# A change to a kernel

A Trainium2 kernel in Tile for eight cores. Each change is traced through the code before it is run; then its result is given, and at the end why.

## The inputs

From the reference program:

~~~python
D_MODEL = 1024
BATCH = 1
SEQ = 512
DEPTH = 1
GRID_W = 64
CTX_LEN = 256
HEAD_DIM = 64
ROPE_THETA = 10000.0
NORM_EPS = 1e-6
Q_BLOCK = 128
DIFF_HEADS = 4
DIFF_V_DIM = 2 * HEAD_DIM
DIFF_WIDTH = DIFF_HEADS * DIFF_V_DIM
GQA_Q_HEADS = 8
GQA_KV_HEADS = 2
GQA_GROUP = GQA_Q_HEADS // GQA_KV_HEADS
GQA_WIDTH = GQA_Q_HEADS * HEAD_DIM
MIX_WIDTH = DIFF_WIDTH + GQA_WIDTH
GQA_KV_WIDTH = GQA_KV_HEADS * HEAD_DIM
IN_COLS = 3 * DIFF_WIDTH + GQA_WIDTH + 2 * GQA_KV_WIDTH
_IN_SPLITS = (DIFF_WIDTH, 2 * DIFF_WIDTH, 3 * DIFF_WIDTH,
              3 * DIFF_WIDTH + GQA_WIDTH, 3 * DIFF_WIDTH + GQA_WIDTH + GQA_KV_WIDTH)
PEER_HEADS = 8
PEER_N_KEYS = 128
PEER_N_EXPERTS = PEER_N_KEYS * PEER_N_KEYS
PEER_QUERY_DIM = 256
PEER_HALF = PEER_QUERY_DIM // 2
PEER_TOPK = 16
PEER_CHUNK = 128
kernel_name = "hymba_diffattn_gqa_peer_dit"
_drawn_inputs = setup_float32
def setup_float32(seed: int = 0) -> dict:
    key = jax.random.key(0)
    ks = jax.random.split(key, 24)
    D = D_MODEL
    nrm = lambda k, shape, s: jax.random.normal(k, shape, jnp.float32) * s
    return {
        "x": nrm(ks[0], (BATCH, SEQ, D), 1.0),
        "c": nrm(ks[1], (BATCH, D), 1.0),
        "ctx": nrm(ks[2], (BATCH, CTX_LEN, D), 1.0),
        "c_ctx": nrm(ks[3], (D,), 1.0),
        "w_mod": nrm(ks[4], (DEPTH, D, 6 * D), 0.5 * D ** -0.5),
        "b_mod": nrm(ks[5], (DEPTH, 6 * D), 0.01),
        "norm1_g": 1.0 + nrm(ks[6], (DEPTH, D), 0.02),
        "norm2_g": 1.0 + nrm(ks[7], (DEPTH, D), 0.02),
        "w_in": nrm(ks[8], (DEPTH, D, IN_COLS), D ** -0.5),
        "w_out": nrm(ks[9], (DEPTH, MIX_WIDTH, D), MIX_WIDTH ** -0.5),
        "diff_lq1": nrm(ks[10], (DEPTH, HEAD_DIM), 0.1),
        "diff_lk1": nrm(ks[11], (DEPTH, HEAD_DIM), 0.1),
        "diff_lq2": nrm(ks[12], (DEPTH, HEAD_DIM), 0.1),
        "diff_lk2": nrm(ks[13], (DEPTH, HEAD_DIM), 0.1),
        "diff_subln_g": 1.0 + nrm(ks[14], (DEPTH, DIFF_V_DIM), 0.02),
        "gqa_q_norm_g": 1.0 + nrm(ks[15], (DEPTH, HEAD_DIM), 0.02),
        "gqa_k_norm_g": 1.0 + nrm(ks[16], (DEPTH, HEAD_DIM), 0.02),
        "peer_wq": nrm(ks[17], (DEPTH, D, PEER_HEADS * PEER_QUERY_DIM), D ** -0.5),
        "peer_subkeys": nrm(ks[18], (DEPTH, PEER_HEADS, 2, PEER_N_KEYS, PEER_HALF), PEER_HALF ** -0.5),
        "peer_u": nrm(ks[19], (DEPTH, PEER_N_EXPERTS, D), D ** -0.5),
        "peer_v": nrm(ks[20], (DEPTH, PEER_N_EXPERTS, D), (PEER_HEADS * PEER_TOPK) ** -0.5),
        "final_norm_g": 1.0 + nrm(ks[21], (D,), 0.02),
    }
def setup_float32(seed=0):
    import zlib
    import numpy as np
    out = dict(_drawn_inputs(seed))
    spreads = {}
    factors = {'b_mod': 5.908,
     'norm1_g': 8.0,
     'norm2_g': 8.0,
     'diff_lq1': 8.0,
     'diff_lq2': 4.989,
     'diff_subln_g': 8.0,
     'gqa_q_norm_g': 8.0,
     'gqa_k_norm_g': 8.0,
     'peer_wq': 3.715,
     'peer_subkeys': 3.704,
     'peer_u': 4.157,
     'peer_v': 3.704,
     'final_norm_g': 2.743}
    for name, (base, spread) in spreads.items():
        noise = np.random.default_rng([zlib.crc32(name.encode()), seed]).standard_normal(out[name].shape)
        drawn = base * np.exp(spread * noise) if base else spread * noise
        out[name] = __import__('jax').numpy.asarray(drawn.astype(out[name].dtype))
    for name, factor in factors.items():
        out[name] = (out[name] * factor).astype(out[name].dtype)
    return out
def setup_inputs():
    return {k: jnp.asarray(v).astype(jnp.bfloat16) for k, v in setup_float32(0).items()}
~~~

## The kernel

This version passes the check below. Parts that the changes do not touch are left out, as marked.

~~~python
import contextlib
import math
import ml_dtypes
import numpy as np
import concourse.bass as bass
from concourse import mybir
BF = mybir.dt.bfloat16
F16 = mybir.dt.float16
F32 = mybir.dt.float32
U32 = mybir.dt.uint32
I32 = mybir.dt.int32
AF = mybir.ActivationFunctionType
OP = mybir.AluOpType
AX = mybir.AxisListType
EPS = 1e-6
LIMIT = 172032
KEEP = ("x1T", "h2", "gfr", "qT", "wq")
def input_shard_spec():
    eight = ("core_a", "core_b", "hbm")
    return {
        "peer_wq": (None, None, eight),
        "peer_subkeys": (None, eight, None, None, None),
        "peer_u": (None, eight, None),
        "peer_v": (None, eight, None),
    }
def _rope_tables():
    half = 16
    freqs = 10000.0 ** (-np.arange(half, dtype=np.float32) / half)
    n = np.arange(512)
    rows, cols = n // 64, n % 64
    cos = np.zeros((512, 64), np.float32)
    sin = np.zeros((512, 64), np.float32)
    for axis, pos in enumerate((rows, cols)):
        ang = pos.astype(np.float32)[:, None] * freqs[None, :].astype(np.float32)
        c, s = np.cos(ang), np.sin(ang)
# ... lines 36 to 41 left out
def kernel(tc, ins, outs):
    nc = tc.nc
    V, S, P, T, SY = nc.vector, nc.scalar, nc.gpsimd, nc.tensor, nc.sync
# ... lines 45 to 55 left out
    iota = np.tile(np.arange(128, dtype=np.float32), (128, 1))
    iota16 = np.tile(np.repeat(np.arange(16, dtype=np.float32), 16), (128, 1))
# ... lines 58 to 62 left out
    with contextlib.ExitStack() as st:
# ... lines 64 to 67 left out
        def bank(shape, dt, name, tag="b"):
            return ps.tile(shape, dt, name=name, tag=tag, bufs=2)
        def bank2(name):
            return ps.tile([128, 1024], F32, name=name, tag="s2", bufs=2)
        held, freed = [], []
        def big(shape, dt, name):
            size = -(-int(np.prod(shape[1:])) * mybir.dt.size(dt) // 32) * 32
            if size <= 600 or name in KEEP:
                return fx.tile(shape, dt, name=name)
            spots = {0, LIMIT - size} | {b for _, b, _ in held} | {a - size for a, _, _ in held if a >= size}
            spots |= {e for pair in freed for e in pair}
            best = None
            for lo in spots:
                hi = lo + size
                if hi > LIMIT or any(a < hi and lo < b for a, b, _ in held):
                    continue
                age = max([n + 1 for n, (a, b) in enumerate(freed) if a < hi and lo < b], default=0)
                key = (age, lo if size > 2100 else -lo, lo)
                if best is None or key < best:
                    best = key
            assert best is not None, (name, size, sorted(held))
            lo = best[2]
            held.append((lo, lo + size, name))
            return cp.tile(shape, dt, name=name, offset=lo)
        def done(*names):
            for n in names:
                for h in [x for x in held if x[2] == n]:
                    held.remove(h)
                    freed.append(h[:2])
# ... lines 97 to 106 left out
        sem = list(cc.sems)
        def send(dst, src, i, **kw):
            inc = cc.remote_dma_broadcast_einops(dst, src, remote_sem=sem[i], **kw)
            cc.wait_inc(sem[i], inc, acquire=[dst])
        ms = tc.manual_schedule()
# ... lines 112 to 115 left out
        S.dma_start(out=rows[0:8, :], in_=ins["c"][0].rearrange("(k p) -> k p", p=128))
        S.dma_start(out=rows[8:16, :], in_=ins["c_ctx"][:].rearrange("(k p) -> k p", p=128))
        bcst_t = big([128, 1536], BF, "bcst_t")
        SY.dma_start(out=bcst_t[:, 0:128], in_=bcst_d[:, 0:128])
        wm1 = big([128, 8, 256], BF, "wm1")
        SY.dma_start(out=wm1[:], in_=ins["w_mod"][0].rearrange("(k p) n -> p k n", p=128)[:, :, bass.ds(pid * 256, 256)])
# ... lines 122 to 126 left out
        SY.dma_start(out=rows[64:72, :], in_=ins["norm1_g"][0].rearrange("(k p) -> k p", p=128))
        idb = bcst_t[:, 0:128]
        iofx = bcst_t[:, 128:384].rearrange("p (a k) -> p a k", a=16)
        rselb = bcst_t[:, 384:1408].rearrange("p (g f) -> p g f", g=8)
        ones = big([128, 128], BF, "ones")
        P.memset(ones[:], 1.0)
        epst = big([128, 1], F32, "epst")
        P.memset(epst[:], EPS)
        QL = big([128, 4, 2, 128], F16, "QL")
        P.memset(QL[:], 0.0)
        def rsqrt_mean(dst, src, n):
            S.activation(dst, src, AF.Ln, scale=1.0 / n, bias=epst[: dst.shape[0], :])
            S.activation(dst, dst, AF.Exp, scale=-0.5)
        rp = bank([128, 16], BF, "rp")
        T.transpose(rp[:], rows[0:16, :], idb[0:16, 0:16])
        cols = big([128, 81], F32, "cols")
        sg = big([128, 16], F32, "sg")
# ... lines 144 to 148 left out
        CV = big([128, 8, 2, 2], F16, "CV")
# ... lines 150 to 153 left out
        for j in range(2):
            for k in range(8):
                for h in range(2):
                    T.matmul(mps[:, j * 2 : j * 2 + 2], lhsT=wm1[:, k, j * 128 : (j + 1) * 128], rhs=CV[:, k, h, :],
                             start=(k == 0 and h == 0), stop=(k == 7 and h == 1))
        mine1 = big([128, 4], F32, "mine1")
        V.tensor_copy(mine1[:], mps[:])
# ... lines 161 to 168 left out
        idh = big([128, 128], F16, "idh")
        V.tensor_copy(idh[:], idb)
        rope = big([128, 2, 4, 64], F32, "rope")
        SY.dma_start(out=rope[:], in_=rope_d[:, :].rearrange("p (a q d) -> p a q d", a=2, q=4))
# ... lines 173 to 183 left out
        lamv = big([128, 4, 64], BF, "lamv")
        for i, n in enumerate(("diff_lq1", "diff_lk1", "diff_lq2", "diff_lk2")):
            SY.dma_start(out=lamv[:, i, :], in_=ins[n][0].partition_broadcast(128))
        xo = big([64, 1024], BF, "xo")
# ... lines 188 to 198 left out
        SY.dma_start(out=cst_t[:], in_=cst_d[:, :])
        SY.dma_start(out=bcst_t[:, 128:1536], in_=bcst_d[:, 128:1536])
        idf = cst_t[:, 0:128]
        blk8 = cst_t[:, 128:256]
        fgr = big([8, 128], BF, "fgr")
        SY.dma_start(out=fgr[:], in_=ins["final_norm_g"][:].rearrange("(k p) -> k p", p=128))
        xT = big([128, 8, 768], BF, "xT")
        ss = big([128, 6], F32, "ss")
        rs = big([128, 6], F32, "rs")
        def sq(q):
            junk = wk.tile([128, 1024], BF, name="junk", bufs=1)
            S.activation(junk[:], xn[q // 2][:, q % 2, :], AF.Square, accum_out=ss[:, q : q + 1])
        def xtrans(q):
            xp = bank([128, 8, 128], BF, "xp", tag="u")
            for k in range(8):
                T.transpose(xp[:, k, :], xn[q // 2][:, q % 2, k * 128 : (k + 1) * 128], idb)
            V.tensor_copy(xT[:, :, q * 128 : (q + 1) * 128], xp[:])
        for q in range(3):
            xtrans(q)
            sq(q)
        rp2 = bank([128, 72], BF, "rp2")
        T.transpose(rp2[:], rows[0:72, :], idb[0:72, 0:72])
        V.tensor_copy(cols[:, 16:72], rp2[:, 16:72])
        bm = cols[:, 16:64]
# ... lines 223 to 225 left out
        A = big([128, 8, 2], F32, "A")
        AH = big([128, 8, 2], F32, "AH")
        AL = big([128, 8, 2], F32, "AL")
        B = big([128, 8, 2], F32, "B")
        SH = big([128, 8, 2, 2], F16, "SH")
        bc2 = lambda t: t.unsqueeze(2).to_broadcast([128, 8, 2])
        V.tensor_add(A[:], M1[:, 8:16, :], bc2(bm[:, 8:16]))
        V.tensor_add(B[:], M1[:, 0:8, :], bc2(bm[:, 0:8]))
# ... lines 234 to 240 left out
        FH = [big([128, 8, 128], F16, f"FH{i}") for i in range(3)]
        FL = [big([128, 8, 128], F16, f"FL{i}") for i in range(3)]
        FV = [big([128, 8, 192], F16, f"FV{i}") for i in range(2)]
        def fold(i, c0, w, lo_acts):
            for k in range(8):
                V.tensor_scalar_mul(FH[i][:, k, :], wi[:, k, c0 : c0 + 128], AH[:, k, w : w + 1])
                if k in lo_acts:
                    S.activation(FL[i][:, k, :], wi[:, k, c0 : c0 + 128], AF.Copy, scale=AL[:, k, w : w + 1])
                else:
                    V.tensor_scalar_mul(FL[i][:, k, :], wi[:, k, c0 : c0 + 128], AL[:, k, w : w + 1])
        xtrans(3)
# ... lines 252 to 262 left out
        def shift(c0, c1):
            for k in range(8):
                T.matmul(shp[:, c0:c1], lhsT=SH[:, k, :, :].rearrange("p w h -> p (w h)"), rhs=wi[:, k, c0:c1], start=(k == 0), stop=(k == 7))
            S.copy(shw[:, 0, c0:c1], shp[:, c0:c1])
            V.tensor_sub(shw[:, 1, c0:c1], shp[:, c0:c1], shw[:, 0, c0:c1])
        def spread(dst, parts):
            for w, c0, c1, o in parts:
                for a in range(2):
                    T.matmul(dst[:, o : o + c1 - c0], lhsT=selt[:, w * 128 : (w + 1) * 128], rhs=shw[:, a, c0:c1], start=(a == 0), stop=(a == 1))
        CT = big([128, 2, 4, 2, 64], F32, "CT")
        ST = big([128, 2, 4, 2, 64], F32, "ST")
# ... lines 274 to 280 left out
        for g in (1, 0):
# ... lines 282 to 284 left out
            P.tensor_copy(ST[:, g, :, 0, :], rope[:, 1, :, :])
            P.tensor_mul(CT[:, g, :, 1, :], rope[:, 0, :, :], gkf[:, 0, g : g + 1, :].to_broadcast([128, 4, 64]))
            P.tensor_mul(ST[:, g, :, 1, :], rope[:, 1, :, :], gkf[:, 1, g : g + 1, :].to_broadcast([128, 4, 64]))
            if g == 1:
                for w in (1, 0):
                    P.tensor_mul(FV[w][:], wi[:, :, 256:448], A[:, :, w].unsqueeze(2).to_broadcast([128, 8, 192]))
        done("xn0", "xn1", "xn2", "rope")
        Y = big([128, 2, 4, 2, 64], F32, "Y")
        Yc = big([128, 2, 2, 64], F32, "Yc")
        VV = big([128, 6, 192], F16, "VV")
        ssg = big([128, 10], F32, "ssg")
        rsg = big([128, 10], F32, "rsg")
        Z = big([128, 2, 4, 2, 64], F32, "Z")
        t2 = big([128, 2, 4, 2, 64], F32, "t2")
        sqc = big([128, 2, 64], F32, "sqc")
        QH = big([128, 4, 2, 2, 64], F16, "QH")
        KN = big([128, 6, 2, 2, 64], F16, "KN")
        KT = [big([128, 768], F16, f"KT{hd}") for hd in range(2)]
        QHT = [big([128, 2, 512], F16, f"QT{hd}") for hd in range(2)]
        two_k, two_q = bank2("two_k"), bank2("two_q")
        PKx, PKc = two_k[:, 0:512], two_k[:, 512:768]
        PQ = two_q[:, 0:512]
        PV = [two_q[:, 512:896], None, None]
        def project(dst, q, parts):
            for n_, W_ in enumerate(parts):
                for k in range(8):
                    T.matmul(dst, lhsT=xT[:, k, q * 128 : (q + 1) * 128], rhs=W_[:, k, :],
                             start=(n_ == 0 and k == 0), stop=(n_ == len(parts) - 1 and k == 7))
        fh = lambda t: t.rearrange("p h d -> p (h d)")
        def split_k(sl, Zk):
            S.copy(KN[:, sl, :, 0, :], Zk)
            V.tensor_sub(KN[:, sl, :, 1, :], Zk, KN[:, sl, :, 0, :])
        def trans_k(lo, n):
            for hd in range(2):
                kp = bank([128, n * 128], F16, "kp", tag="u")
                for j in range(n):
                    T.transpose(kp[:, j * 128 : (j + 1) * 128], KN[:, lo + j, hd, :, :].rearrange("p a d -> p (a d)"), idh[:])
                (S.copy if hd == 0 else V.tensor_copy)(KT[hd][:, lo * 128 : (lo + n) * 128], kp[:])
        def split_q(sl):
            zf = Z[:, 0, sl, :, :].rearrange("p q h d -> p (q h) d")
            qh = QH[:, sl, :, :, :].rearrange("p q h a d -> p (q h) a d")
            S.copy(qh, zf.unsqueeze(2).to_broadcast([128, zf.shape[1], 2, 64]))
            V.tensor_sub(QL[:, sl, :, 0:64], Z[:, 0, sl, :, :], QH[:, sl, :, 0, :])
        def trans_q(a):
            for hd in range(2):
                qp = bank([128, 2, 256], F16, "qp", tag="u")
                for j in range(2):
                    T.transpose(qp[:, 0, j * 128 : (j + 1) * 128], QH[:, 2 * a + j, hd, :, :].rearrange("p a d -> p (a d)"), idh[:])
                    T.transpose(qp[:, 1, j * 128 : (j + 1) * 128], QL[:, 2 * a + j, hd, :], idh[:])
                (S.copy if hd == 0 else V.tensor_copy)(QHT[hd][:, :, a * 256 : (a + 1) * 256], qp[:])
        def rope_side(g, sl, o):
            n = sl.stop - sl.start
            f = lambda t: t[:, g, sl, :, :].rearrange("p q h d -> p (q h d)")
            hv = lambda t: f(t).rearrange("p (a h i) -> p a h i", h=2, i=16)
            sqx = wk.tile([128, 4, 64], F32, name="sqx", bufs=1)
# ... lines 340 to 346 left out
            Zg = Z[:, g, sl, 1, :]
            V.tensor_mul(Zg, Zg, rsg[:, o : o + n].unsqueeze(2).to_broadcast([128, n, 64]))
        shift(0, 128)
        for q in range(2):
            project(PKc[:, q * 128 : (q + 1) * 128], q, (FH[1], FL[1]))
        sk = bank([128, 256], F32, "sk")
        spread(sk, ((0, 0, 128, 0), (1, 0, 128, 128)))
        S.copy(shb_k[:].rearrange("p w n -> p (w n)"), sk[:])
        fold(2, 128, 0, (1, 3, 5, 7))
        for q in range(4):
# ... lines 357 to 366 left out
        for q in range(4):
            project(PQ[:, q * 128 : (q + 1) * 128], 2 + q, (FH[2], FL[2]))
            if q == 0:
                spread(sv, ((0, 128, 448, 0), (1, 256, 448, 320)))
                S.copy(shb_v[:], sv[:])
        for j in range(2):
            V.scalar_tensor_tensor(Yc[:, j, 1, :], Yc[:, j, 1, :], rsg[:, 8 + j : 9 + j], gkf[:, 0, 1, :], op0=OP.mult, op1=OP.mult)
# ... lines 374 to 376 left out
        def project_v(t):
            if t % 2 == 0 and t:
                PV[t // 2] = bank([128, 384], F32, "pv")
            project(PV[t // 2][:, (t % 2) * 192 : (t % 2 + 1) * 192], t, (FV[1 if t < 2 else 0],))
        def evac_v(t):
            o = 320 if t < 2 else 128
            V.scalar_tensor_tensor(VV[:, t, :], PV[t // 2][:, (t % 2) * 192 : (t % 2 + 1) * 192], rs[:, t : t + 1],
                                   shb_v[:, o : o + 192], op0=OP.mult, op1=OP.add)
# ... lines 385 to 403 left out
        def score(u):
            hd, q = u % 2, u // 2
            sp = bank2("sp")
            for a in range(2):
                lq = QHT[hd][:, a, q * 128 : (q + 1) * 128]
                T.matmul(sp[:, 0:512], lhsT=lq, rhs=KT[hd][:, 0:512], start=(a == 0), stop=(a == 1))
                T.matmul(sp[:, 512:768], lhsT=lq, rhs=KT[hd][:, 512:768], start=(a == 0), stop=(a == 1))
            nm = wk.tile([128, 1], F32, name="nm", bufs=4)
            V.tensor_reduce(nm[:], sp[:, 0:768], axis=AX.X, op=OP.max, negate=True)
            sm = wk.tile([128, 1], F32, name="sm", bufs=4)
            S.activation(pts[u % 4][:], sp[:, 0:768], AF.Exp, bias=nm[:], accum_out=sm[:])
            st_[u] = sm
        def ptrans(u):
            pt, pT = pts[u % 4], pTs[u % 3]
            pp = bank([128, 768], F16, "pp", tag="u")
            for kt in range(6):
                T.transpose(pp[:, kt * 128 : (kt + 1) * 128], pt[:, kt * 128 : (kt + 1) * 128], idh[:])
            V.tensor_copy(pT[:, 0:512], pp[:, 0:512])
            S.copy(pT[:, 512:768], pp[:, 512:768])
            V.reciprocal(st_[u][:], st_[u][:])
        def values(u):
            hd, q = u % 2, u // 2
            c0, c1 = (0, 128) if hd == 0 else (128, 192)
            op_ = bank([128, 128], F32, "op_")
            for kt in range(6):
                T.matmul(op_[:, 0 : c1 - c0], lhsT=pTs[u % 3][:, kt * 128 : (kt + 1) * 128], rhs=VV[:, kt, c0:c1], start=(kt == 0), stop=(kt == 5))
            S.activation(osb[:, q, c0:c1], op_[:, 0 : c1 - c0], AF.Copy, scale=st_[u][:])
        mps2 = None
        def mod2_part(j):
            for k in range(8):
                for h in range(2):
                    T.matmul(mps2[:, j : j + 1], lhsT=wm2[:, k, j * 128 : (j + 1) * 128], rhs=CV[:, k, h, 0:1],
                             start=(k == 0 and h == 0), stop=(k == 7 and h == 1))
        score(0)
        score(1)
        trans_q(1)
        for t in range(3):
            evac_v(t)
        score(2)
        ptrans(0)
        for t in range(3, 6):
            evac_v(t)
        score(3)
        ptrans(1)
        values(0)
        for u in range(4, 8):
            score(u)
            ptrans(u - 2)
            values(u - 3)
        for u in (6, 7):
            ptrans(u)
            values(u - 1)
        values(7)
        send(oR[:], osb[:].rearrange("p q d -> p (q d)"), 2, rearrange="R (S p) f -> S (R p) f")
        mps2 = bank([128, 4], F32, "mps2")
        for j in range(4):
            mod2_part(j)
        mine2 = big([128, 4], F32, "mine2")
        V.tensor_copy(mine2[:], mps2[:])
        send(mod2[:], mine2[:], 1, repeat="R p f -> S p R f")
        done("KN", "QH", "QL", "KT0", "KT1", "QT0", "QT1", "VV", "pt0", "pt1", "pt2", "pt3", "pT0", "pT1", "pT2")
        done("CT", "ST", "Y", "Yc", "Z", "t2", "sqc", "gkf", "shb_k", "shb_v", "wm2")
        u_src = ins["peer_u"][0].rearrange("(i p) d -> p i d", p=128)
        uT, uns = [], []
        def u_load(c, after=None):
            uT.append(big([128, 8, 256], BF, f"uT{c}"))
            uns.append(big([128, 2, 1024], BF, f"un{c}"))
            if after is not None:
                P.tensor_copy(uns[c][:, 0, 0:1], after)
            SY.dma_start(out=uns[c][:], in_=u_src[:, c * 2 : c * 2 + 2, :])
        def u_trans(i, eng, tag="u"):
            up = bank([128, 8, 128], BF, "up", tag=tag)
            for k in range(8):
                T.transpose(up[:, k, :], uns[i // 2][:, i % 2, k * 128 : (k + 1) * 128], idb)
            eng(uT[i // 2][:, :, (i % 2) * 128 : (i % 2 + 1) * 128], up[:])
            if i % 2 == 1:
                done(f"un{i // 2}")
        for c in range(4):
            u_load(c)
        rp3 = bank([128, 81], BF, "rp3")
        T.transpose(rp3[:], rows[0:81, :], idb[0:81, 0:81])
        V.tensor_copy(cols[:, 72:81], rp3[:, 72:81])
        n2 = cols[:, 72:80]
        sub = cols[:, 80:81]
        lpr = big([128, 2, 64], F32, "lpr")
        lv = lamv[:].rearrange("p (a b) d -> p a b d", b=2)
        V.tensor_mul(lpr[:], lv[:, :, 0, :], lv[:, :, 1, :])
        ls = big([128, 2], F32, "ls")
        V.tensor_reduce(ls[:], lpr[:], axis=AX.X, op=OP.add)
        S.activation(ls[:], ls[:], AF.Exp)
        nlam = big([128, 1], F32, "nlam")
        lam_init = 0.8 - 0.6 * math.exp(0.0)
        V.tensor_sub(nlam[:], ls[:, 1:2], ls[:, 0:1])
        V.tensor_scalar_add(nlam[:], nlam[:], -lam_init)
        subg = big([128, 1], F32, "subg")
        V.tensor_scalar_mul(subg[:], sub, 1.0 - lam_init)
        xoT = big([128, 8, 64], BF, "xoT")
        xop = bank([128, 8, 64], BF, "xop")
        for k in range(8):
            T.transpose(xop[:, k, :], xo[:, k * 128 : (k + 1) * 128], idb[0:64, 0:64])
        V.tensor_copy(xoT[:], xop[:])
        m2 = big([128, 32], F32, "m2")
        V.tensor_add(m2[:], mod2[:].rearrange("p r f -> p (r f)"), bm[:, 16:48])
        g1, B2, g2 = m2[:, 0:8], m2[:, 8:16], m2[:, 24:32]
        A2 = big([128, 8], F32, "A2")
        V.scalar_tensor_tensor(A2[:], m2[:, 16:24], 1.0, n2, op0=OP.add, op1=OP.mult)
        skT = big([128, 2, 128], BF, "skT")
        skp = bank([128, 2, 128], BF, "skp")
        for a in range(2):
            T.transpose(skp[:, a, :], skn[:, a, :], idb)
        V.tensor_copy(skT[:], skp[:])
        u_trans(0, S.copy)
        oRv = oR[:].rearrange("p (q d) -> p q d", q=4)
        dp = bank([128, 4, 128], F16, "dp")
        gp = bank([128, 4, 64], F32, "gp")
        idv = idh[:].rearrange("p (r s t) -> p r s t", r=4, s=2)
        for q in range(4):
            T.transpose(dp[:, q, :], oRv[:, q, 0:128], idh[:])
        for s in range(2):
            for q in range(4):
                T.matmul(gp[s * 64 : (s + 1) * 64, q, :], lhsT=oRv[:, q, 128:192], rhs=idv[:, :, s, :], start=True, stop=True)
        dpv = dp[:].rearrange("p q (h s t) -> p q h s t", h=4, s=2)
        OT = big([128, 8, 4, 16], F16, "OT")
        nl1 = big([128, 4, 4, 16], F32, "nl1")
        V.tensor_scalar_mul(nl1[:].rearrange("p h q t -> p q h t"), dpv[:, :, :, 1, :], nlam[:])
        od = big([128, 4, 4, 16], F32, "od")
        V.tensor_add(od[:].rearrange("p h q t -> p q h t"), nl1[:].rearrange("p h q t -> p q h t"), dpv[:, :, :, 0, :])
        S.copy(OT[:, 4:8, :, :].rearrange("p r q t -> p q r t"), gp[:].rearrange("p q (r t) -> p q r t", r=4))
        sqd = big([128, 256], BF, "sqd")
        odf = od[:].rearrange("p h q t -> p (h q t)")
        V.tensor_mul(sqd[:], odf, odf)
        dsp = bank([128, 256], F32, "dsp")
        T.matmul(dsp[:], lhsT=ones[:], rhs=sqd[:], start=True, stop=True)
        xps_ = bank([128, 8, 64], F32, "xps_")
        def out_proj(dt, kk, first, last):
            T.matmul(xps_[:, dt, :], lhsT=wo[:, kk, dt * 128 : (dt + 1) * 128], rhs=OT[:, kk, :, :].rearrange("p q t -> p (q t)"),
                     start=first, stop=last)
        u_trans(1, V.tensor_copy)
        for c in range(4, 8):
            u_load(c, od[:, 0, 0, 0:1])
        rsd = big([128, 256], F32, "rsd")
        rsqrt_mean(rsd[:], dsp[:], 128)
        V.scalar_tensor_tensor(OT[:, 0:4, :, :].rearrange("p h q t -> p (h q t)"), odf, subg[:],
                               rsd[:], op0=OP.mult, op1=OP.mult)
        for dt in range(8):
            for kk in (4, 5, 6, 7, 0, 1, 2, 3):
                out_proj(dt, kk, kk == 4, kk == 3)
        u_trans(2, S.copy)
        x1T = big([128, 8, 64], F32, "x1T")
        sq1 = big([128, 8, 64], BF, "sq1")
        xa = big([128, 8, 64], F32, "xa")
        halves = [slice(0, 4), slice(4, 8)]
        for hs in halves:
            V.tensor_mul(x1T[:, hs, :], xps_[:, hs, :], g1[:, hs].unsqueeze(2).to_broadcast([128, 4, 64]))
            V.tensor_add(x1T[:, hs, :], x1T[:, hs, :], xoT[:, hs, :])
            S.activation(sq1[:, hs, :], x1T[:, hs, :], AF.Square)
        V.tensor_mul(xa[:], x1T[:], A2[:].unsqueeze(2).to_broadcast([128, 8, 64]))
        s1p = bank([128, 64], F32, "s1p")
        for k in range(8):
            T.matmul(s1p[:], lhsT=ones[:], rhs=sq1[:, k, :], start=(k == 0), stop=(k == 7))
        rs2 = big([128, 64], F32, "rs2")
        rsqrt_mean(rs2[:], s1p[:], 1024)
        V.tensor_mul(xa[:], xa[:], rs2[:].unsqueeze(1).to_broadcast([128, 8, 64]))
        h2 = big([128, 8, 64], F16, "h2")
        V.tensor_add(h2[:], xa[:], B2.unsqueeze(2).to_broadcast([128, 8, 64]))
        done("wo", "osb", "xoT", "OT", "nl1", "od", "sqd", "rsd", "sq1", "xa", "xo")
        send(hT[:], h2[:].rearrange("p k t -> p (k t)"), 3, repeat="R p f -> S p R f")
        iox = big([128, 128, 16], BF, "iox")
        P.tensor_copy(iox[:], bcst_t[:, 1408:1536].unsqueeze(2).to_broadcast([128, 128, 16]))
        ebase = big([128, 16], F32, "ebase")
        P.memset(ebase[:], math.e)
        act = big([128, 4, 16, 128], BF, "act")
        x1g = big([128, 4, 128], F32, "x1g")
        xpg = bank([128, 4, 128], F32, "xpg")
        xst = big([128, 4, 16, 8], F32, "xst")
        P.tensor_copy(xst[:], x1T[:].rearrange("p g (q t) -> p q t g", q=4))
        for q in range(4):
            T.transpose(xpg[:, q, :], xst[:, q, :, :].rearrange("p t g -> p (t g)"), idf)
        V.tensor_copy(x1g[:], xpg[:])
        fgp = bank([128, 8], BF, "fgp")
        T.transpose(fgp[:], fgr[:], idb[0:8, 0:8])
        fgc = big([128, 8], F32, "fgc")
        V.tensor_copy(fgc[:], fgp[:])
        gfr = big([128, 2, 128], F32, "gfr")
        gfp = bank([128, 2, 128], F32, "gfp")
        for a, src in enumerate((g2, fgc[:])):
            rep = big([128, 16, 8], F32, f"rep{a}")
            P.tensor_copy(rep[:], src.unsqueeze(1).to_broadcast([128, 16, 8]))
            T.transpose(gfp[:, a, :], rep[:].rearrange("p t g -> p (t g)"), idf)
        V.tensor_copy(gfr[:], gfp[:])
        for i in range(3, 7):
            u_trans(i, S.copy if i % 2 == 0 else V.tensor_copy)
        def hk(k):
            return hT[:, :, k * 64 : (k + 1) * 64]
        qT = big([128, 2, 4, 8, 16], F16, "qT")
        for a in range(2):
            qp_ = bank([128, 8, 4, 16], F32, "qp_")
            for k in range(8):
                T.matmul(qp_[:], lhsT=wq[:, k, a * 128 : (a + 1) * 128], rhs=hk(k), start=(k == 0), stop=(k == 7))
            (S.copy if a else V.tensor_copy)(qT[:, a, :, :, :].rearrange("p q r t -> p r q t"), qp_[:])
        scs, parts = {}, {}
        def route_scores(q):
            sc = bank([128, 2, 128], F32, "sc")
            for a in range(2):
                T.matmul(sc[:, a, :], lhsT=qT[:, a, q, :, :].rearrange("p r t -> p (r t)"), rhs=skT[:, a, :], start=True, stop=True)
            scs[q] = sc
        def route_top(q):
            sc = scs[q]
            v16 = wk.tile([128, 2, 16], F32, name="v16")
            ix = wk.tile([128, 2, 16], U32, name="ix")
            for a in range(2):
                w1 = wk.tile([128, 128], F32, name="w1")
                V.max(v16[:, a, 0:8], sc[:, a, :])
                V.max_index(ix[:, a, 0:8], v16[:, a, 0:8], sc[:, a, :])
                V.match_replace(w1[:], in_to_replace=v16[:, a, 0:8], in_values=sc[:, a, :], imm_value=-3e38)
                V.max(v16[:, a, 8:16], w1[:])
                V.max_index(ix[:, a, 8:16], v16[:, a, 8:16], w1[:])
            ixf = wk.tile([128, 2, 16], BF, name="ixf")
            V.tensor_copy(ixf[:], ix[:])
            cand = wk.tile([128, 16, 16], F32, name="cand")
            V.tensor_tensor(cand[:], v16[:, 0, :].unsqueeze(2).to_broadcast([128, 16, 16]),
                            v16[:, 1, :].unsqueeze(1).to_broadcast([128, 16, 16]), op=OP.add)
            cf = cand[:].rearrange("p a b -> p (a b)")
            best = wk.tile([128, 16], F32, name="best")
            pos = wk.tile([128, 16], U32, name="pos")
            w2 = wk.tile([128, 256], F32, name="w2")
            V.max(best[:, 0:8], cf)
            V.max_index(pos[:, 0:8], best[:, 0:8], cf)
            V.match_replace(w2[:], in_to_replace=best[:, 0:8], in_values=cf, imm_value=-3e38)
            V.max(best[:, 8:16], w2[:])
            V.max_index(pos[:, 8:16], best[:, 8:16], w2[:])
            ex = wk.tile([128, 16], F32, name="ex")
            zs = wk.tile([128, 1], F32, name="zs")
            V.tensor_scalar(ex[:], best[:], best[:, 0:1], None, op0=OP.subtract)
            P.tensor_tensor(ex[:], ebase[:], ex[:], op=OP.pow)
            ab = wk.tile([128, 2, 16], U32, name="ab")
            V.tensor_scalar(ab[:, 0, :], pos[:], 4, None, op0=OP.logical_shift_right)
            V.tensor_scalar(ab[:, 1, :], pos[:], 15, None, op0=OP.bitwise_and)
            abf = wk.tile([128, 2, 16], BF, name="abf")
            V.tensor_copy(abf[:], ab[:])
            ct = wk.tile([128, 3, 16], BF, name="ct")
            eq = wk.tile([128, 2, 16, 16], BF, name="eq")
            V.tensor_tensor(eq[:], abf[:].unsqueeze(2).to_broadcast([128, 2, 16, 16]),
                            iofx.unsqueeze(1).to_broadcast([128, 2, 16, 16]), op=OP.is_equal)
            V.tensor_mul(eq[:], eq[:], ixf[:].unsqueeze(3).to_broadcast([128, 2, 16, 16]))
            with nc.allow_low_precision("key indices below 128 are exact in bf16"):
                V.tensor_reduce(ct[:, 0:2, :], eq[:].rearrange("p c a k -> p c k a"), axis=AX.X, op=OP.add)
            parts[q] = ct, ex, zs
        def route_gate(q):
            ct, ex, zs = parts[q]
            V.tensor_reduce(zs[:], ex[:], axis=AX.X, op=OP.add)
            V.reciprocal(zs[:], zs[:])
            V.tensor_scalar_mul(ct[:, 2, :], ex[:], zs[:])
        def route_send(q):
            ct = parts[q][0]
            tp = bank([16, 3, 128], BF, "tp")
            for a in range(3):
                T.transpose(tp[:, a, :], ct[:, a, :], idb)
            cto = wk.tile([16, 3, 128], BF, name="cto", bufs=4)
            V.tensor_copy(cto[:], tp[:])
            send(cr[q][:], cto[:], 4 + q, rearrange="R k c (S t) -> S (R k) c t")
        hot = {}
        def one_hot(q):
            At = big([128, 128, 16], BF, f"At{q}")
            Bt = big([128, 128, 16], BF, f"Bt{q}")
            bc = lambda c: cr[q][:, c, :].unsqueeze(1).to_broadcast([128, 128, 16])
            V.tensor_tensor(Bt[:], iox[:], bc(1), op=OP.is_equal)
            V.tensor_tensor(At[:], iox[:], bc(0), op=OP.is_equal)
            hot[q] = At, Bt, big([128, 8, 16, 16], BF, f"Gs{q}")
        def one_hot_gate(q):
            At = hot[q][0]
            V.tensor_tensor(At[:], At[:], cr[q][:, 2, :].unsqueeze(1).to_broadcast([128, 128, 16]), op=OP.mult)
        def gates(q, half, n, tag):
            At, Bt, Gs = hot[q]
            for g in range(half * 8, half * 8 + 8, n):
                gps = bank2("gps")[:].rearrange("p (t f) -> p t f", t=8) if n == 8 else bank([128, 4, 128], F32, "gps4", tag="u")[:]
                for t in range(n):
                    T.matmul(gps[:, t, :], lhsT=Bt[:, :, g + t], rhs=At[:, :, g + t], start=True, stop=True)
                S.copy(Gs[:, :, :, g : g + n].rearrange("p s i t -> p t (s i)"), gps)
            if half:
                send(Gr[q][:], Gs[:].rearrange("p s i t -> p s (i t)"), 8 + q, rearrange="R p S f -> S p R f")
                done(f"At{q}", f"Bt{q}", f"Gs{q}")
        vt = []
        v_src = ins["peer_v"][0].rearrange("(i p) d -> p i d", p=128)
        def expert_in(i):
            ap_ = bank([128, 8, 4, 16], F32, "ap_", tag="u")
            for k in range(8):
                T.matmul(ap_[:], lhsT=uT[i // 2][:, k, (i % 2) * 128 : (i % 2 + 1) * 128], rhs=hk(k), start=(k == 0), stop=(k == 7))
            S.activation(act[:, :, i, :].rearrange("p q (r t) -> p r q t", t=16), ap_[:], AF.Gelu)
            if i % 2 == 0:
                t = big([128, 2, 1024], BF, f"vt{i // 2}")
                S.copy(t[:, 0, 0:1], act[:, 0, i, 0:1])
                SY.dma_start(out=t[:], in_=v_src[:, i : i + 2, :])
                vt.append(t)
            else:
                done(f"uT{i // 2}")
        Ws = {}
        def weigh(q, lo, hi):
            if lo == 0:
                Ws[q] = big([128, 16, 128], BF, f"W{q}")
            V.tensor_mul(Ws[q][:, lo:hi, :].rearrange("p i (r t) -> p i r t", t=16),
                         act[:, q, lo:hi, :].rearrange("p i (r t) -> p i r t", t=16),
                         Gr[q][:].rearrange("p r (i t) -> p i r t", t=16)[:, lo:hi])
        route_scores(0)
        route_scores(1)
        route_top(0)
        route_gate(0)
        for i in range(16):
            if i < 9:
                u_trans(7 + i, S.copy, "s2")
            expert_in(i)
            if i == 3:
                route_send(0)
                route_top(1)
                one_hot(0)
                route_gate(1)
                one_hot_gate(0)
            if i == 7:
                route_scores(2)
                route_send(1)
                route_top(2)
                one_hot(1)
                route_gate(2)
                one_hot_gate(1)
            if i in (8, 9):
                gates(0, i - 8, 8, "s2")
            if i == 11:
                route_scores(3)
                route_send(2)
                weigh(0, 0, 8)
                route_top(3)
                one_hot(2)
                route_gate(3)
            if i in (12, 13):
                gates(1, i - 12, 8, "s2")
        S.preload_act_table_set("natural_log_exp_and_others")
        weigh(0, 8, 16)
        one_hot_gate(2)
        ysum = {}
        def finish_sum(q):
            rp_ = bank([128, 128], F32, "rp_")
            for g in range(8):
                T.matmul(rp_[:], lhsT=rselb[:, g, :], rhs=pr[q][g // 4][:, g % 4 * 128 : (g % 4 + 1) * 128], start=(g == 0), stop=(g == 7))
            y = wk.tile([128, 128], F32, name="y")
            V.tensor_mul(y[:], rp_[:], gfr[:, 0, :])
            V.tensor_add(y[:], y[:], x1g[:, q, :])
            ysq = wk.tile([128, 128], F32, name="ysq")
            ys = wk.tile([128, 1], F32, name="ys")
            S.activation(ysq[:], y[:], AF.Square, accum_out=ys[:])
            ysum[q] = y, ys
        def finish_norm(q):
            y, ys = ysum[q]
            yp = bank([128, 1], F32, "yp")
            T.matmul(yp[:], lhsT=blk8, rhs=ys[:], start=True, stop=True)
            yr_s = wk.tile([128, 1], F32, name="yr_s")
            rsqrt_mean(yr_s[:], yp[:], 1024)
            yo = wk.tile([128, 128], BF, name="yo")
            V.scalar_tensor_tensor(yo[:], y[:], yr_s[:], gfr[:, 1, :], op0=OP.mult, op1=OP.mult)
            send(yr[q][:], yo[:], 20 + q, repeat="R (p g) f -> S (R p) (g f)", sizes={"g": 8})
            SY.dma_start(out=out[0, q * 128 : (q + 1) * 128, :], in_=yr[q][:])
        for q in range(4):
            vp = bank2("vp")
            pb = wk.tile([128, 1024], BF, name="pb")
            for h in range(2):
                for i in range(16):
                    if i == 8:
                        if q == 0 and h == 0:
                            route_send(3)
                        if q == 0 and h == 1:
                            one_hot(3)
                            one_hot_gate(3)
                        if q and h:
                            finish_norm(q - 1)
                    T.matmul(vp[:, h * 512 : (h + 1) * 512], lhsT=Ws[q][:, i, :], rhs=vt[i // 2][:, i % 2, h * 512 : (h + 1) * 512], start=(i == 0), stop=(i == 15))
                V.tensor_copy(pb[:, h * 512 : h * 512 + 256], vp[:, h * 512 : h * 512 + 256])
                S.copy(pb[:, h * 512 + 256 : (h + 1) * 512], vp[:, h * 512 + 256 : (h + 1) * 512])
                send(pr[q][h][:], pb[:, h * 512 : (h + 1) * 512], 12 + 2 * q + h, rearrange="R (S p) f -> S (R p) f")
                if q == 0:
                    for half in range(2):
                        gates(2 + h, half, 4, "u")
                    if h == 0:
                        weigh(1, 0, 16)
                if h == 0 and q:
                    finish_sum(q - 1)
                    if q < 3:
                        weigh(q + 1, 0, 16)
        finish_sum(3)
        finish_norm(3)
        ms.__exit__(None, None, None)
~~~

## The check

Each version is built for the chip and then run in the instruction-level simulator with its race detector on. The run must end, and the outputs must be finite and agree with the reference within bounds. A version can fail by a data race, a semaphore race, a deadlock, NaN or inf, wrong values, a read of memory that it has not written, or a refusal by the build. The simulator fills memory that was never written with NaN and refuses most reads of bytes that still belong to an earlier tile. Tile gives a tile its slot at its first write; tiles of one tag take their slots in the order in which the code first writes them, while other ready work may be reordered; a deadlock over slots is found when the kernel is built.

## Change 1, to the kernel above

~~~diff
--- before.py
+++ after.py
@@ -463,6 +463,10 @@
         send(mod2[:], mine2[:], 1, repeat="R p f -> S p R f")
         done("KN", "QH", "QL", "KT0", "KT1", "QT0", "QT1", "VV", "pt0", "pt1", "pt2", "pt3", "pT0", "pT1", "pT2")
         done("CT", "ST", "Y", "Yc", "Z", "t2", "sqc", "gkf", "shb_k", "shb_v", "wm2")
+        iox = big([128, 128, 16], BF, "iox")
+        P.tensor_copy(iox[:], bcst_t[:, 1408:1536].unsqueeze(2).to_broadcast([128, 128, 16]))
+        ebase = big([128, 16], F32, "ebase")
+        P.memset(ebase[:], math.e)
         u_src = ins["peer_u"][0].rearrange("(i p) d -> p i d", p=128)
         uT, uns = [], []
         def u_load(c, after=None):
@@ -505,6 +509,13 @@
         m2 = big([128, 32], F32, "m2")
         V.tensor_add(m2[:], mod2[:].rearrange("p r f -> p (r f)"), bm[:, 16:48])
         g1, B2, g2 = m2[:, 0:8], m2[:, 8:16], m2[:, 24:32]
+        fgp = bank([128, 8], BF, "fgp")
+        T.transpose(fgp[:], fgr[:], idb[0:8, 0:8])
+        fgc = big([128, 8], F32, "fgc")
+        V.tensor_copy(fgc[:], fgp[:])
+        reps = [big([128, 16, 8], F32, f"rep{a}") for a in range(2)]
+        for a, src in enumerate((g2, fgc[:])):
+            P.tensor_copy(reps[a][:], src.unsqueeze(1).to_broadcast([128, 16, 8]))
         A2 = big([128, 8], F32, "A2")
         V.scalar_tensor_tensor(A2[:], m2[:, 16:24], 1.0, n2, op0=OP.add, op1=OP.mult)
         skT = big([128, 2, 128], BF, "skT")
@@ -552,11 +563,13 @@
         x1T = big([128, 8, 64], F32, "x1T")
         sq1 = big([128, 8, 64], BF, "sq1")
         xa = big([128, 8, 64], F32, "xa")
+        xst = big([128, 4, 16, 8], F32, "xst")
         halves = [slice(0, 4), slice(4, 8)]
         for hs in halves:
             V.tensor_mul(x1T[:, hs, :], xps_[:, hs, :], g1[:, hs].unsqueeze(2).to_broadcast([128, 4, 64]))
             V.tensor_add(x1T[:, hs, :], x1T[:, hs, :], xoT[:, hs, :])
             S.activation(sq1[:, hs, :], x1T[:, hs, :], AF.Square)
+        P.tensor_copy(xst[:], x1T[:].rearrange("p g (q t) -> p q t g", q=4))
         V.tensor_mul(xa[:], x1T[:], A2[:].unsqueeze(2).to_broadcast([128, 8, 64]))
         s1p = bank([128, 64], F32, "s1p")
         for k in range(8):
@@ -568,31 +581,19 @@
         V.tensor_add(h2[:], xa[:], B2.unsqueeze(2).to_broadcast([128, 8, 64]))
         done("wo", "osb", "xoT", "OT", "nl1", "od", "sqd", "rsd", "sq1", "xa", "xo")
         send(hT[:], h2[:].rearrange("p k t -> p (k t)"), 3, repeat="R p f -> S p R f")
-        iox = big([128, 128, 16], BF, "iox")
-        P.tensor_copy(iox[:], bcst_t[:, 1408:1536].unsqueeze(2).to_broadcast([128, 128, 16]))
-        ebase = big([128, 16], F32, "ebase")
-        P.memset(ebase[:], math.e)
         act = big([128, 4, 16, 128], BF, "act")
+        for i in range(3, 7):
+            u_trans(i, S.copy if i % 2 == 0 else V.tensor_copy)
         x1g = big([128, 4, 128], F32, "x1g")
         xpg = bank([128, 4, 128], F32, "xpg")
-        xst = big([128, 4, 16, 8], F32, "xst")
-        P.tensor_copy(xst[:], x1T[:].rearrange("p g (q t) -> p q t g", q=4))
         for q in range(4):
             T.transpose(xpg[:, q, :], xst[:, q, :, :].rearrange("p t g -> p (t g)"), idf)
         V.tensor_copy(x1g[:], xpg[:])
-        fgp = bank([128, 8], BF, "fgp")
-        T.transpose(fgp[:], fgr[:], idb[0:8, 0:8])
-        fgc = big([128, 8], F32, "fgc")
-        V.tensor_copy(fgc[:], fgp[:])
         gfr = big([128, 2, 128], F32, "gfr")
         gfp = bank([128, 2, 128], F32, "gfp")
-        for a, src in enumerate((g2, fgc[:])):
-            rep = big([128, 16, 8], F32, f"rep{a}")
-            P.tensor_copy(rep[:], src.unsqueeze(1).to_broadcast([128, 16, 8]))
-            T.transpose(gfp[:, a, :], rep[:].rearrange("p t g -> p (t g)"), idf)
+        for a in range(2):
+            T.transpose(gfp[:, a, :], reps[a][:].rearrange("p t g -> p (t g)"), idf)
         V.tensor_copy(gfr[:], gfp[:])
-        for i in range(3, 7):
-            u_trans(i, S.copy if i % 2 == 0 else V.tensor_copy)
         def hk(k):
             return hT[:, :, k * 64 : (k + 1) * 64]
         qT = big([128, 2, 4, 8, 16], F16, "qT")
@@ -673,14 +674,14 @@
         def one_hot_gate(q):
             At = hot[q][0]
             V.tensor_tensor(At[:], At[:], cr[q][:, 2, :].unsqueeze(1).to_broadcast([128, 128, 16]), op=OP.mult)
-        def gates(q, half, n, tag):
+        def gates(q, part, n):
             At, Bt, Gs = hot[q]
-            for g in range(half * 8, half * 8 + 8, n):
+            for g in range(part * n, part * n + n, n):
                 gps = bank2("gps")[:].rearrange("p (t f) -> p t f", t=8) if n == 8 else bank([128, 4, 128], F32, "gps4", tag="u")[:]
                 for t in range(n):
                     T.matmul(gps[:, t, :], lhsT=Bt[:, :, g + t], rhs=At[:, :, g + t], start=True, stop=True)
                 S.copy(Gs[:, :, :, g : g + n].rearrange("p s i t -> p t (s i)"), gps)
-            if half:
+            if part == 16 // n - 1:
                 send(Gr[q][:], Gs[:].rearrange("p s i t -> p s (i t)"), 8 + q, rearrange="R p S f -> S p R f")
                 done(f"At{q}", f"Bt{q}", f"Gs{q}")
         vt = []
@@ -726,16 +727,17 @@
                 route_gate(2)
                 one_hot_gate(1)
             if i in (8, 9):
-                gates(0, i - 8, 8, "s2")
+                gates(0, i - 8, 8)
             if i == 11:
                 route_scores(3)
-                route_send(2)
                 weigh(0, 0, 8)
                 route_top(3)
+            if i in (12, 13):
+                gates(1, i - 12, 8)
+            if i == 12:
+                route_send(2)
                 one_hot(2)
                 route_gate(3)
-            if i in (12, 13):
-                gates(1, i - 12, 8, "s2")
         S.preload_act_table_set("natural_log_exp_and_others")
         weigh(0, 8, 16)
         one_hot_gate(2)
@@ -766,23 +768,19 @@
             pb = wk.tile([128, 1024], BF, name="pb")
             for h in range(2):
                 for i in range(16):
-                    if i == 8:
-                        if q == 0 and h == 0:
-                            route_send(3)
-                        if q == 0 and h == 1:
-                            one_hot(3)
-                            one_hot_gate(3)
-                        if q and h:
-                            finish_norm(q - 1)
+                    if i % 4 == 0 and 0 < 2 * q + h < 3:
+                        gates(2 + q, i // 4, 4)
+                    if i == 12 and q == 0:
+                        (route_send if h == 0 else weigh)(*((3,) if h == 0 else (1, 0, 16)))
+                    if i == 8 and q and h:
+                        finish_norm(q - 1)
                     T.matmul(vp[:, h * 512 : (h + 1) * 512], lhsT=Ws[q][:, i, :], rhs=vt[i // 2][:, i % 2, h * 512 : (h + 1) * 512], start=(i == 0), stop=(i == 15))
                 V.tensor_copy(pb[:, h * 512 : h * 512 + 256], vp[:, h * 512 : h * 512 + 256])
                 S.copy(pb[:, h * 512 + 256 : (h + 1) * 512], vp[:, h * 512 + 256 : (h + 1) * 512])
                 send(pr[q][h][:], pb[:, h * 512 : (h + 1) * 512], 12 + 2 * q + h, rearrange="R (S p) f -> S (R p) f")
-                if q == 0:
-                    for half in range(2):
-                        gates(2 + h, half, 4, "u")
-                    if h == 0:
-                        weigh(1, 0, 16)
+                if q == 0 and h == 1:
+                    one_hot(3)
+                    one_hot_gate(3)
                 if h == 0 and q:
                     finish_sum(q - 1)
                     if q < 3:
~~~

### Trace

1. Hunks in order.
 - `iox` (4096 B) and `ebase` (64 B), with their GpSimd writes, move up before `u_load`.
 - `fgp` (tag "b"), `fgc` and both `rep` tiles (512 B each) move to just after `m2`; both rep copies stay on GpSimd.
 - `xst` (2048 B) moves before the `halves` loop, and its GpSimd copy follows that loop.
 - `u_trans(3..6)` now precede `xpg`, and `gfp` reads `reps[a]`.
 - `gates(q, half, n, tag)` becomes `gates(q, part, n)`.
 - In the expert loop `route_send(2)`, `one_hot(2)` and `route_gate(3)` move from i=11 to i=12.
 - In the final loop `gates(2)` and `gates(3)` are cut into four and interleaved; `route_send(3)`, `weigh(1)` and `one_hot(3)` move.

2. `iox`. The writer is `P.tensor_copy(iox[:], bcst_t[:, 1408:1536]...)`. Its source was loaded by `SY.dma_start(out=bcst_t[:, 128:1536], ...)`, far earlier, and `bcst_t` is never in a printed `done`. The new tile may land on bytes of `KN`, `QH` or others just passed to `done`. Is any of those still used later? Their last users all stand above in the code, so Tile's wait for them points backwards. The GpSimd queue is held only by work that precedes it.

3. Space for `iox` and `xst`. Growth is 4096 B from the first `u_load` and 2048 B from `x1T` until the old places, against `LIMIT = 172032`. The tiles at that time include `uT` 32768, at most seven `un` at 28672, `wo` 16384, `iox` 4096, `bcst_t` 3072, `xo` 2048 and about 12 KiB of small work tiles: near 97 KiB. Receive buffers are not printed, so the exact total cannot be formed. After the `done("wo", ...)` the live set matches the old one.

4. `fgp`, `fgc`, `reps`. The order is `T.transpose(fgp...)`, `V.tensor_copy(fgc...)`, then `P.tensor_copy(reps[a][:], src...)`. Sources are `g2`, a slice of `m2` written by the `V.tensor_add` two lines above, and `fgc`. Both are in SBUF, so GpSimd is legal; the Trainium skill states that it cannot touch PSUM. The names `rep0` and `rep1` are distinct, and 512 B sends both to `fx`, so neither shares bytes with the other.

5. Tag "b" order becomes `rp3, xop, fgp, skp, dp, gp, dsp, xps_, s1p, xpg, gfp, qp_, qp_`. With two slots, does any tile wait on a later reader? `fgp` needs `rp3`, read by the `cols` copy; `skp` needs `xop`, read by the `xoT` copy; `dp` needs `fgp`, read by the `fgc` copy; `gp` needs `skp`, read by the `skT` copy; `dsp` needs `dp`, read by `nl1` and `od`; `xps_` needs `gp`, read by the `OT` copy; `s1p` needs `dsp`, read by `rsqrt_mean`; `xpg` needs `xps_`, read by the `x1T` products; `gfp` needs `s1p`. Every reader comes first in the code. TensorE now waits through `fgc` on VectorE's wait for `mod2`, but each core issues `send(mod2[:], mine2[:], 1, ...)` earlier, so no cross-core cycle forms.

6. `xst`. `P.tensor_copy(xst[:], x1T...)` stands after both halves of `x1T` are written, and Tile orders it. The GpSimd lines just before it are the `u_load` marks from `od`, which depend on earlier work. `xst` is not in the `done` list that follows, so its bytes stay held until the `xpg` transposes.

7. `u_trans(3..6)` read `uns[1]` to `uns[3]`, loaded by the first four `u_load` calls. They use tag "u", evacuated alternately by VectorE and ScalarE. `act` is allocated before them as before, and no read precedes its write. `gfp` transposes `reps[0]` and `reps[1]`, fp32 through `idf`, as fp32 output requires.

8. `gates` arithmetic. With n=8, calls part=0 and 1 give g=0 and g=8, and the send fires at `16 // 8 - 1` = 1. With n=4, parts 0, 1, 2, 3 give g=0, 4, 8, 12; the send fires at 3. All 16 columns of `Gs` are written before `send(Gr[q]...)`, once each.

9. Expert loop. i=11: `route_scores(3)`, `weigh(0,0,8)`, `route_top(3)`. i=12: `gates(1,0,8)`, then `route_send(2)`, `one_hot(2)`, `route_gate(3)`. i=13: `gates(1,1,8)`. Now `route_top(3)` writes `ct` number 3 before `route_send(2)` has read `ct` number 2. Does that deadlock over the tag `ct`? With one buffer it would only wait: the VectorE reduce into `ct` 3 would need transposes emitted later, which run on TensorE and need nothing behind that reduce. The pool line is left out, but `name="junk", bufs=1` and `name="sqx", bufs=1` override the default, so a default of one is unlikely. With two, `ct` 3 takes the slot of `ct` 1, last read by `route_send(1)` at i=7. `ex` and `zs` are better placed: number 2 was consumed by `route_gate(2)` at i=7.

10. Tag "b" there keeps its sequence `sc2, tp1, sc3, tp2, tp3`. `sc3` and `tp2` take the slots of `sc2` and `tp1`, both read out at i=7; `tp3` takes `sc3`'s, read at i=11. All waits point backwards. `route_gate(2)` at i=7 completes `ct` 2 before its transposes.

11. Final loop, q=0. h=0: 2q+h=0, no gates; i=12 runs `route_send(3)`. h=1: 2q+h=1, so i=0, 4, 8, 12 run `gates(2, 0..3, 4)`. `At2` got its gate from `one_hot_gate(2)` before the loop. At i=12 `Gr[2]` is sent, then `weigh(1, 0, 16)` runs; `Gr[1]` was sent at i=13 of the expert loop. After h=1 come `one_hot(3)` and `one_hot_gate(3)`, reading `cr[3]`, whose send was at h=0.

12. q=1. h=0: 2q+h=2, so `gates(3, 0..3, 4)` run after `hot[3]` exists, and `Ws[1]` exists for the value matmuls. After h=0, `weigh(2)` uses `Gr[2]`, already sent. h=1: 2q+h=3, no gates; i=8 runs `finish_norm(0)`. q=2: after h=0 `weigh(3)` uses `Gr[3]`, sent at q=1, h=0, i=12. q=3: no `weigh`. Every use follows its producer, each on its own semaphore index: 4+q, 8+q, 12+2q+h or 20+q.

13. PSUM in the interleave. A `vp` accumulation stays open while `gps4` matmuls use start=True. The Trainium skill says such a start clears bits over one bank and the quadrants written. `gps4` has tag "u" and `vp` has "s2", so the banks differ and the open sum is kept. Within `gps4` each matmul starts and stops alone on disjoint columns, so clearing bits loses no data. Four `gps4` tiles alternate over two slots, each emptied by `S.copy` into `Gs`; ScalarE's prior work is the earlier `pb` copy, so TensorE is not caught in a cycle.

14. Weighing. No producer is left behind its reader, and no index range is skipped. The riskiest new access is the write of `ct` 3 ahead of `route_send(2)`; the explicit `bufs=1` on `junk` points to a larger default, and `route_send(1)` at i=7 frees its slot. Earlier `iox` and `xst` leave a modest doubt over placement. The forecast is that the check will be passed.

Verdict before the run: it passes the check (chance of passing: 86 in 100).

### Result

The version passed the check.

## Why change 1 passed

A near version read memory that it had not written, or went out of bounds:

~~~text
concourse.bass_interp.WorkerFailure: Worker process crashed during simulation: 1 (exit code 1), 3 (exit code 1), 4 (exit code 1), 5 (exit code 1), 7 (exit code 1), 8 (exit code 1)
Worker 1 raised RuntimeError: Attempt to read data for sbuf tensor cr2_112 (id: 12) accessed memory that's uninitialized
(The other workers' errors are in this exception's `raised`, and on stderr.)
~~~

From that version to this one:

~~~diff
--- before.py
+++ after.py
@@ -733,10 +733,10 @@
                 weigh(0, 0, 8)
                 route_top(3)
-                one_hot(2)
-                route_gate(3)
             if i in (12, 13):
                 gates(1, i - 12, 8)
             if i == 12:
                 route_send(2)
+                one_hot(2)
+                route_gate(3)
         S.preload_act_table_set("natural_log_exp_and_others")
         weigh(0, 8, 16)
~~~

The change moves `route_send(2)` from `i == 11` to `i == 12`. What it feeds is `one_hot(2)`, which reads `cr[2]` through `bc(1)` and `bc(0)`. Peers fill that buffer through `send(cr[q][:], cto[:], 4 + q, ...)`.

The deciding rule is a settled fact about the tools: `cc.wait_inc(sem[i], inc, acquire=[dst])` stops no engine when it is traced. It makes this core's later accesses of `dst`, not its earlier ones, wait for the count. The two comparisons against `iox` must therefore stand after `route_send(2)`. In this version they do: under `if i == 12:` come `route_send(2)`, `one_hot(2)`, `route_gate(3)`, in that order. The version before the change had the same order at `i == 11`.

The near version left `one_hot(2)` at `i == 11`, ahead of the send. Its reads of `cr[2]` then waited for nothing, and worker 1 stopped with "sbuf tensor cr2_112 (id: 12) accessed memory that's uninitialized". The name fits `cr[2]`; the message names no instruction, but of the calls that the two versions place differently only `one_hot(2)` reads `cr[2]`, so the reader is one of those comparisons. Why six of eight workers are listed is not shown.

Elsewhere the order also holds: `one_hot(3)` follows `route_send(3)`, and each `weigh` follows the last `gates` part for its `Gr[q]`.

On a chip. No chip run of this version is shown, and a pass in the simulator leaves that open.

The trace in hindsight. The forecast was right. Step 9 lists the order that decides the case, "then `route_send(2)`, `one_hot(2)`, `route_gate(3)`", but uses it only for slots of `ct`. Step 11 checks the matching read for `cr[3]`; for `cr[2]` there are only general statements, step 12's "Every use follows its producer" and step 14's "No producer is left behind its reader". Step 14 ranks the `ct` slot as riskiest, while the near version failed on `cr2`.

Step 9 guessed the pool's default buffer count, since that line is left out; step 3 could not total the receive buffers. The pass settles both doubts for the build: the slots of `ct` do not deadlock, and the earlier `iox` and `xst` fit.

To carry over. When a change moves a send whose `wait_inc` declares the arrival, check that every read of the received buffer still comes after that send in the code, because an earlier read is given no wait.
